# A change to a kernel

A Trainium2 kernel in Tile. Each change is traced through the code before it is run; then its result is given, and at the end why.

## The inputs

From the reference program:

~~~python
D_MODEL = 1024
BATCH = 1
SEQ = 1024
DEPTH = 1
D_MIX = D_MODEL
D_A = D_MIX // 2
D_B = D_MIX - D_A
HEADS_A = 4
HEAD_DIM_A = D_A // HEADS_A
HEADS_B = 8
CHUNK = 128
CONV_B_WIDTH = 31
D_FF = 2816
CONV_F_WIDTH = 3
D_IN = 2 * D_A + 2 * D_B
LN_EPS = 1e-5
DEEPNORM_ALPHA = (2.0 * DEPTH) ** 0.25
DEEPNORM_BETA = (8.0 * DEPTH) ** -0.25
kernel_name = "hybrid_sgu_conformer_convffn_deepnorm"
_first_inputs = setup_inputs
_narrow_inputs = setup_inputs
~~~

The reference program's inputs, by name, type and shape:

~~~text
x: float32 [1, 1024, 1024]
w_in: float32 [1024, 2048]
b_in: float32 [2048]
ln_a_g: float32 [4, 128]
ln_a_b: float32 [4, 128]
w_spatial: float32 [4, 128, 128]
b_spatial: float32 [4, 128]
conv_b_w: float32 [31, 512]
conv_b_b: float32 [512]
ln_b_g: float32 [512]
ln_b_b: float32 [512]
w_out: float32 [1024, 1024]
b_out: float32 [1024]
ln1_g: float32 [1024]
ln1_b: float32 [1024]
w_up: float32 [1024, 5632]
conv_f_w: float32 [3, 5632]
conv_f_b: float32 [5632]
w_down: float32 [2816, 1024]
ln2_g: float32 [1024]
ln2_b: float32 [1024]
~~~

## The kernel

This version passes the check below. Parts that the changes do not touch are left out, as marked.

~~~python
import numpy as np
import concourse.bacc as bacc
import concourse.bass as bass
import concourse.tile as tile
from concourse import mybir
from concourse.bass_utils import run_bass_kernel_spmd
from concourse.masks import make_identity
F32 = mybir.dt.float32
F32R = mybir.dt.float32r
AF = mybir.ActivationFunctionType
ALU = mybir.AluOpType
PSUM = bass.MemoryType.PSUM
P = 128
D = 1024
S = 1024
KT = D // P
NF = 22
KW = 31
PAD = KW - 1
EPS = 1e-5
ALPHA = 2.0 ** 0.25
NP = NF // 2
NOFF = 6
PRIO = 400
UA = 4
MORE = 24
FILL = 17
C_BIN = 0
C_LAG = C_BIN + 16
C_LAB = C_LAG + 4
C_CBW = C_LAB + 4
C_CBB = C_CBW + 4 * KW
C_LBG = C_CBB + 4
C_LBB = C_LBG + 4
C_CFW = C_LBB + 4
C_CFB = C_CFW + 2 * NF * 3
C_END = C_CFB + 2 * NF
def build(tc, xT, x, w_in, w_out, w_up, w_down, cvec, wsT, rows, bsp, out):
    nc = tc.nc
    ts = lambda i, n: slice(i * n, (i + 1) * n)
    with tc.tile_pool(name="const", bufs=1) as cp, tc.tile_pool(name="w", bufs=1) as wp, tc.tile_pool(
        name="a", bufs=16
    ) as ap_, tc.tile_pool(name="b", bufs=16) as bp, tc.tile_pool(name="raw", bufs=6) as rawp, tc.tile_pool(
        name="xr", bufs=8
    ) as xp, tc.tile_pool(name="r", bufs=3) as rp, tc.tile_pool(
        name="st", bufs=3
    ) as stp, tc.tile_pool(name="mm", bufs=2, space=PSUM) as mmp, tc.tile_pool(
        name="d", bufs=1, space=bass.MemoryType.DRAM
    ) as dp:
        cv = cp.tile([P, C_END], F32, name="cv")
        ident = cp.tile([P, P], F32, name="ident")
        def col(i):
            return cv[:, i : i + 1]
        def A(dt, name, shape=(P, 1024)):
            return ap_.tile(list(shape), dt, tag="A", name=name)
        def load(src, name):
            t = rawp.tile([P, 1024], F32, tag="raw", name=name)
            nc.sync.dma_start(t, src)
            return t
        last_pool = [None]
        def split(raw, hi, lo, hi_eng, lo_eng):
            if hi_eng is nc.scalar:
                nc.scalar.copy(hi, raw)
            else:
                hi_eng.tensor_copy(hi, raw)
            lo_eng.tensor_tensor(out=lo, in0=raw, in1=hi.bitcast(F32), op=ALU.subtract)
            if lo_eng is nc.gpsimd:
                last_pool[0] = nc.cur_bb.bb.instructions[-1]
        def wsplit(raw, name, lo_eng=None):
            hi = wp.tile([P, 1024], F32R, tag="whi", name=f"{name}h", bufs=2)
            lo = wp.tile([P, 1024], F32R, tag="wlo", name=f"{name}l", bufs=2)
            split(raw, hi, lo, nc.scalar, lo_eng or nc.gpsimd)
            return hi, lo
        epst = cp.tile([P, 1], F32, name="epst")
        x1d, xb, braw = {}, {}, []
        def xop(name, pool=None):
            if pool is None:
                return [[A(F32R, f"{name}{q}{i}", (P, 2, 512)) for i in range(2)] for q in "hl"]
            return [
                [pool.tile([P, 2, 512], F32R, tag="B", name=f"{name}{q}{i}") for i in range(2)] for q in "hl"
            ]
        def rstd_row(mv, name, shift):
            ve = stp.tile([P, 4], F32, tag="row", name=f"row{name}", bufs=4)
            hv, sd, y, t = (ve[:, i : i + 1] for i in range(4))
            v = nc.vector
            nc.scalar.activation(sd, mv[:, 1:2], AF.Sqrt, bias=epst)
            v.tensor_scalar(out=hv, in0=mv[:, 1:2], scalar1=-0.5, scalar2=-0.5 * EPS, op0=ALU.mult, op1=ALU.add)
            v.reciprocal(y, sd)
            v.scalar_tensor_tensor(out=t, in0=y, scalar=hv, in1=y, op0=ALU.mult, op1=ALU.mult)
            v.scalar_tensor_tensor(out=y, in0=t, scalar=1.5, in1=y, op0=ALU.add, op1=ALU.mult)
            if not shift:
                return y, None
            v.scalar_tensor_tensor(out=sd, in0=mv[:, 0:1], scalar=-1.0, in1=y, op0=ALU.mult, op1=ALU.mult)
            return y, sd
        def rstd(var, mu, n, name):
            hv, y, t, nb = (
                stp.tile([P, n], F32, tag=f"{q}{n}", name=f"{q}{name}", bufs=2) for q in ("hv", "y", "t", "nb")
# ... lines 98 to 107 left out
        with tc.tile_pool(name="ps", bufs=2, space=PSUM) as psp:
            def misc(name, shape=(P, 512)):
                return psp.tile(list(shape), F32, tag="misc", name=name)
# ... lines 111 to 113 left out
            warm = rawp.tile([P, 1024], F32, tag="raw", name="warm")
            warmr = wp.tile([P, 1024], F32R, tag="whi", name="warmr", bufs=2)
            nc.vector.memset(warm[:, 0:512], 0.0)
            nc.vector.tensor_copy(warmr[:, 0:512], warm[:, 0:512])
            wps = psp.tile([P, 512], F32, tag="cacc", name="warmps")
            for _ in range(6):
                nc.tensor.matmul(wps, warmr[:, 0:P], warmr[:, 0:512], start=True, stop=True)
            def raw_w(i):
                w_raw[i] = rawp.tile([P, 1024], F32, tag="raw", name=f"wr{i}")
                w_hl[i] = (
                    wp.tile([P, 1024], F32R, tag="whi", name=f"w{i}h", bufs=2),
                    wp.tile([P, 1024], F32R, tag="wlo", name=f"w{i}l", bufs=2),
                )
            def part_w(i, a, b, eng):
                nc.sync.dma_start(w_raw[i][:, a:b], w_in[order[i]][:, a:b])
                split(w_raw[i][:, a:b], w_hl[i][0][:, a:b], w_hl[i][1][:, a:b], nc.scalar, eng)
            def part_x(k, a, b):
                if a == 0:
                    xraw[k] = A(F32, f"xraw{k}")
                    xhi[k] = bp.tile([P, 1024], F32R, tag="B", name=f"xhi{k}")
                    xlo[k] = bp.tile([P, 1024], F32R, tag="B", name=f"xlo{k}")
                nc.sync.dma_start(xraw[k][:, a:b], xT[k][:, a:b])
                split(xraw[k][:, a:b], xhi[k][:, a:b], xlo[k][:, a:b], nc.scalar, nc.vector)
# ... lines 137 to 152 left out
            for j in range(4):
                t = xp.tile([P, PAD + S], F32, tag="x", name=f"ybin{j}")
                nc.gpsimd.memset(t[:, 0:PAD], 0.0)
                ybin.append(t)
            wraw = rp.tile([P, 2, 4, P], F32, tag="R", name="wsraw")
            whl = rp.tile([P, 2, 4, P], F32R, tag="R", name="wshl")
            ones = cp.tile([P, P], F32, name="ones")
            onesr = cp.tile([P, P], F32R, name="onesr")
            def spatial_setup():
# ... lines 162 to 174 left out
                for h in range(4):
# ... lines 176 to 178 left out
                    )
            def mm_steps(ps, w, ks, rhs_hi, rhs_lo, halves=(0, 1)):
                hi, lo = w
                for k in ks:
                    for wt, xt, first in ((hi, rhs_hi, True), (hi, rhs_lo, False), (lo, rhs_hi, False)):
                        for hf in halves:
                            nc.tensor.matmul(
                                ps[hf] if isinstance(ps, list) else ps[:, ts(hf, 512)], wt[:, ts(k, P)], xt(k, hf),
                                start=first and k == 0, stop=(not first) and wt is lo and k == KT - 1,
                            )
# ... lines 189 to 191 left out
            def conv_part(j, hf):
                xin, off = ybin[j], hf * 512
                n = next(i for i, p in enumerate(pairs) if (j, hf) in p)
                if n not in ptile:
                    ptile[n] = [
                        xp.tile([P, 1054], F32, tag="x", name=f"part{n}_{i}")[:, 0:1024].rearrange(
# ... lines 198 to 214 left out
            def conv(j, hf):
                xin, off = ybin[j], hf * 512
                acc = psp.tile([P, 512], F32, tag="cacc", name=f"acc{j}_{hf}")
# ... lines 218 to 252 left out
            def fill(n):
                for _ in range(min(n, left[0])):
                    if not next(queue, False):
                        break
                    left[0] -= 1
            yb_hl = {}
            def ln_b(hf):
                assert all((j, hf) in done for j in range(4))
                xn = []
                for c in range(2):
                    if hf == 0:
                        xn.append(A(F32, f"xn{hf}_{c}", (P, 2, 512)))
                    else:
                        xn.append(wp.tile([P, 2, 512], F32, tag=("whi", "wlo")[c], name=f"xn{hf}_{c}", bufs=2))
                xn = [xn[c // 2][:, c % 2] for c in range(4)]
                st = stp.tile([P, 4, 6], F32, tag="bst", name=f"bst{hf}")
                mv = stp.tile([P, 4, 2], F32, tag="bmv", name=f"bmv{hf}")
# ... lines 270 to 294 left out
            def sgu_norm(hs):
                st = stp.tile([P, 16, 6], F32, tag="ast", name=f"ast{hs[0]}", bufs=1)
                mv = stp.tile([P, 16, 2], F32, tag="amv", name=f"amv{hs[0]}", bufs=1)
# ... lines 298 to 347 left out
            def glu(j, pg, pa):
                sg = A(F32, f"sg{j}")
                nc.scalar.activation(sg, pg, AF.Sigmoid, bias=col(C_BIN + 12 + j))
                for i, p in enumerate(pa if isinstance(pa, list) else [pa]):
                    n = 512 if isinstance(pa, list) else 1024
                    nc.vector.scalar_tensor_tensor(
                        out=ybin[j][:, PAD + i * n : PAD + (i + 1) * n], in0=p, scalar=col(C_BIN + 8 + j),
                        in1=sg[:, ts(i, n)], op0=ALU.add, op1=ALU.mult,
                    )
            def prefetch(i):
                if i < 16:
                    w_raw[i] = load(w_in[order[i]], f"wr{i}")
            def presplit(i):
                if i < 16:
                    w_hl[i] = wsplit(w_raw[i], f"w{i}")
            pss = {}
            pss[0] = mmp.tile([P, 1024], F32, tag="mm", name="ps0")
# ... lines 365 to 378 left out
            for i in range(2, 16):
# ... lines 380 to 382 left out
                ps = mmp.tile([P, 1024], F32, tag="mm", name=f"ps{i}")
# ... lines 384 to 406 left out
                else:
                    h = ct
                    with tc.high_priority(offset=PRIO):
                        if h < UA:
                            us[h] = A(F32, f"u{h}")
                        else:
                            us[h] = xp.tile([P, PAD + S], F32, tag="x", name=f"u{h}")[:, 0:1024]
# ... lines 414 to 430 left out
            def load_wo(k, lo_eng):
                raw = load(w_out[k], f"wor{k}")
                if k == korder[0]:
                    wo[k] = wsplit(raw, f"wo{k}", lo_eng)
                    return
                hi = bp.tile([P, 1024], F32R, tag="B", name=f"woh{k}")
                lo = bp.tile([P, 1024], F32R, tag="B", name=f"wol{k}")
                split(raw, hi, lo, nc.scalar, lo_eng)
                wo[k] = (hi, lo)
# ... lines 440 to 451 left out
            brow = rp.tile([P, 1024], F32, tag="R", name="brow")
# ... lines 453 to 455 left out
            def load_res(s):
                t = xp.tile([P, PAD + S], F32, tag="x", name=f"xres{s}")
                nc.sync.dma_start(t[:, 0:1024], x[s])
                with tc.issue_after(last_pool[0]):
                    nc.gpsimd.tensor_tensor(out=t[:, 0:1024], in0=t[:, 0:1024], in1=brow, op=ALU.add)
                xs_[s] = t[:, 0:1024]
            for s in range(4):
                load_res(s)
            g1 = rp.tile([P, 1024], F32, tag="R", name="g1row")
            b1 = rp.tile([P, 1024], F32, tag="R", name="b1row")
            nc.sync.dma_start(g1, rows[1:2].broadcast_to([P, 1024]))
            nc.sync.dma_start(b1, rows[2:3].broadcast_to([P, 1024]))
            def ytile(k, s):
                j, hf, so = k % 4, s // 4, s % 4
                if k < 4:
                    return [t[:, j % 2, ts(so, P)] for t in ya_hl[j // 2, hf]]
                return [t[j // 2][:, j % 2, ts(so, P)] for t in yb_hl[hf]]
            def out_steps(po, s, k, first, last):
                yh, yl = ytile(k, s)
                wh, wl = wo[k]
                for i, (a, b) in enumerate(((yh, wh), (yh, wl), (yl, wh))):
                    for hf in range(2):
                        nc.tensor.matmul(
                            po[:, ts(hf, 512)], a, b[:, ts(hf, 512)], start=first and i == 0, stop=last and i == 2
                        )
            def ln_rows(t, ps, name, shift=True):
                st = stp.tile([P, 2, 6], F32, tag="lst", name=f"lst{name}")
                mv = stp.tile([P, 2], F32, tag="lmv", name=f"lmv{name}")
                nc.vector.scalar_tensor_tensor(out=t, in0=t, scalar=ALPHA, in1=ps, op0=ALU.mult, op1=ALU.add)
                for i in range(2):
                    nc.vector.bn_stats(st[:, i], t[:, ts(i, 512)])
                nc.vector.bn_aggr(mv, st)
                return (*rstd_row(mv, name, shift), mv[:, 0:1])
# ... lines 489 to 501 left out
            def keep_x1(s):
                x1d[s] = dp.tile([P, D], F32, name=f"x1d{s}")
                nc.sync.dma_start(x1d[s], xs_[s])
            def x1_T(s):
                so = s % 4
                if so == 0:
                    xb[0, 0], xb[1, 0] = xop("b11"), xop("b21")
                    braw.extend(rawp.tile([P, 2, 512], F32, tag="raw", name=f"braw{i}") for i in range(2))
                t = xs_[s]
                for g in range(2):
                    tp = psp.tile([P, 4, P], F32, tag=("misc", "cacc")[g], name=f"x1t{s}_{g}")
# ... lines 513 to 522 left out
            for s in range(2):
                po[s] = mmp.tile([P, 1024], F32, tag="mm", name=f"po{s}")
            for n, k in enumerate(korder):
                for s in range(2):
                    out_steps(po[s], s, k, n == 0, n == KT - 1)
            with tc.high_priority(offset=PRIO):
                for _ in lnb1:
                    pass
            for s in range(2):
                ln1(s, po[s])
            for s in range(2, 8):
                if s >= 4:
                    load_res(s)
                po[s] = mmp.tile([P, 1024], F32, tag="mm", name=f"po{s}")
                for n, k in enumerate(korder):
                    out_steps(po[s], s, k, n == 0, n == KT - 1)
                    if s >= 4 and n == 3:
                        x1_T(s - 4)
                ln1(s, po[s])
            up0 = []
            for i in range(2):
                up0.append(wsplit(load(w_up[i * NF], f"ur{i}"), f"u{i}"))
        hd = {}
        ups, uw = {}, {}
        def unit_ps(f, pool, tag):
            ups[f] = [pool.tile([P, 1024], F32, tag=tag, name=f"up{q}{f}", bufs=2) for q in "gv"]
        def prod(out, w, x, first, last):
            for k in range(4):
                for i, (a, b) in enumerate(((0, 0), (0, 1), (1, 0))):
                    nc.tensor.matmul(
                        out, w[a][:, ts(k, P)], x[b][k // 2][:, k % 2],
                        start=first and k == 0 and i == 0, stop=last and k == 3 and i == 2,
                        skip_group_check=True,
                    )
        def conv3(ct, ps, c, halves=((0, 1024),)):
            w = lambda k: col(C_CFW + 3 * ct + k)
            for a, b in halves:
                nc.scalar.activation(c[:, a:b], ps[:, a:b], AF.Identity, bias=col(C_CFB + ct), scale=w(2))
                for k, sh in ((1, 1), (0, 2)):
                    o = max(a, sh)
                    nc.vector.scalar_tensor_tensor(
                        out=c[:, o:b], in0=ps[:, o - sh : b - sh], scalar=w(k), in1=c[:, o:b], op0=ALU.mult,
                        op1=ALU.add,
                    )
        def gate_tile(f, halves=((0, 1024),)):
            cg = rp.tile([P, 1024], F32, tag="R", name=f"cg{f}")
            conv3(f, ups[f][0], cg, halves)
            nc.scalar.activation(cg, cg, AF.Silu)
            return cg
        def value_tile(f, cg, halves=((0, 1024),)):
            cval = rp.tile([P, 1024], F32, tag="R", name=f"cv{f}")
            conv3(NF + f, ups[f][1], cval, halves)
            nc.vector.tensor_tensor(out=cg, in0=cg, in1=cval, op=ALU.mult)
            hd[f] = dp.tile([P, S], F32, name=f"hd{f}")
            nc.sync.dma_start(hd[f], cg)
        raws = {}
        def xt(name):
            return xp.tile([P, PAD + S], F32, tag="x", name=name)[:, 0:1024]
        def load_unit(f):
            if f < NF:
                raws[f] = []
                for i in range(2):
                    t = xt(f"ur{f}_{i}")
                    nc.sync.dma_start(t, w_up[f + i * NF])
                    raws[f].append(t)
        def op_tile(name, n):
            if n % 2:
                t = wp.tile([P, 1024], F32R, tag=("whi", "wlo")[n // 2 % 2], name=name, bufs=2)
            else:
                t = A(F32R, name)
            return t[:, 0:512], t[:, 512:1024]
        nop = [0]
        def split_op(raw, name):
            hi, lo = op_tile(name, nop[0])
            nop[0] += 1
            split(raw, hi, lo, nc.scalar, nc.gpsimd)
            return hi, lo
        def prep_unit(f):
            if f >= NF:
                return
            (g, v), tt = raws[f], nc.vector.tensor_tensor
            a11, a12, a21, a22 = g[:, 0:512], g[:, 512:1024], v[:, 0:512], v[:, 512:1024]
            sa, sb = xt(f"sa{f}"), xt(f"sb{f}")
            s1, s2, s3, s4 = sa[:, 0:512], sa[:, 512:1024], sb[:, 0:512], sb[:, 512:1024]
            w = uw[f] = {}
            w[1] = split_op(a11, f"wa{f}")
            w[2] = split_op(a12, f"wb{f}")
            tt(out=s1, in0=a21, in1=a22, op=ALU.add)
            tt(out=s2, in0=s1, in1=a11, op=ALU.subtract)
            w[6] = split_op(s2, f"ws2{f}")
            w[5] = split_op(s1, f"ws1{f}")
            tt(out=s3, in0=a11, in1=a21, op=ALU.subtract)
            w[7] = split_op(s3, f"ws3{f}")
            tt(out=s4, in0=a12, in1=s2, op=ALU.subtract)
            w[3] = split_op(s4, f"ws4{f}")
            w[4] = split_op(a22, f"wd{f}")
        def unit(f):
            z, y = ups[f][0][:, 0:512], ups[f][0][:, 512:1024]
            x, w22 = ups[f][1][:, 0:512], ups[f][1][:, 512:1024]
            w = uw[f]
            sa = rawp.tile([P, 1024], F32, tag="raw", name=f"pa{f}")
            sb = rawp.tile([P, 1024], F32, tag="raw", name=f"pb{f}")
            p1, u2, p5 = sa[:, 0:512], sa[:, 512:1024], sb[:, 0:512]
            v = nc.vector.tensor_tensor
            prod(x, w[1], xb[0, 0], True, False)
            prod(z, w[2], xb[1, 0], True, True)
            nc.scalar.copy(p1, x)
            prod(x, w[6], xt_[2], False, False)
            v(out=z, in0=z, in1=p1, op=ALU.add)
            prod(y, w[5], xt_[1], True, False)
            nc.scalar.copy(u2, x)
            prod(x, w[7], xt_[3], False, False)
            nc.scalar.copy(p5, y)
            prod(y, w[3], xb[1, 1], False, True)
            v(out=w22, in0=x, in1=p5, op=ALU.add)
            v(out=y, in0=y, in1=u2, op=ALU.add)
            prod(x, w[4], xt_[4], False, True)
        xt_ = {}
        with tc.tile_pool(name="tx", bufs=2, space=PSUM) as txp:
# ... lines 642 to 644 left out
            def x1_T2(s):
# ... lines 646 to 648 left out
                for g in range(2):
                    tp = txp.tile([P, 4, P], F32, tag=f"tx{g}", name=f"x1u{s}_{g}")
                    for c in range(4):
                        nc.tensor.transpose(tp[:, c], t[:, ts(g * 4 + c, P)], ident)
                    for i in range(2):
                        split(
                            tp[:, 2 * i : 2 * i + 2], xb[g, 1][0][i][:, :, sl], xb[g, 1][1][i][:, :, sl],
                            nc.scalar, nc.vector,
                        )
                    tps.append(tp)
                return tps
            def x1_sums(s, tps):
                sl = ts(s % 4, P)
                ta, tb = (xt(f"tq{s}_{i}").rearrange("p (a c d) -> p a c d", a=2, c=4) for i in range(2))
                t1, t2, t3, t4 = ta[:, 0], ta[:, 1], tb[:, 0], tb[:, 1]
                tt = nc.vector.tensor_tensor
                for i in range(2):
                    q = slice(2 * i, 2 * i + 2)
                    raw = braw[i][:, :, sl]
                    tt(out=t1[:, q], in0=tps[0][:, q], in1=raw, op=ALU.subtract)
                    tt(out=t2[:, q], in0=tps[1][:, q], in1=t1[:, q], op=ALU.subtract)
                    tt(out=t3[:, q], in0=t2[:, q], in1=raw, op=ALU.subtract)
                    tt(out=t4[:, q], in0=xb[1, 0][0][i][:, :, sl].bitcast(F32), in1=t2[:, q], op=ALU.subtract)
                    tt(out=t4[:, q], in0=t4[:, q], in1=xb[1, 0][1][i][:, :, sl].bitcast(F32), op=ALU.add)
                for n, t in ((2, t2), (1, t1), (3, t3), (4, t4)):
                    for i in range(2):
                        split(
                            t[:, 2 * i : 2 * i + 2], xt_[n][0][i][:, :, sl], xt_[n][1][i][:, :, sl],
                            nc.scalar, nc.gpsimd,
                        )
            unit_ps(0, mmp, "mm")
            def first_steps(q, hf, ks):
                for k in ks:
                    for n, (a, b) in enumerate(((0, 0), (0, 1), (1, 0))):
                        nc.tensor.matmul(
                            ups[0][q][:, ts(hf, 512)], up0[q][a][:, ts(k, P)], xb[k // 4, hf][b][k % 4 // 2][:, k % 2],
                            start=k == 0 and n == 0, stop=k == KT - 1 and n == 2,
                        )
            load_unit(1)
            tps = {}
            for q in range(2):
                for k in range(KT):
                    first_steps(q, 0, [k])
                    if q == 0 and k in (0, 2, 4):
                        tps[4 + k // 2] = x1_T2(4 + k // 2)
                        x1_sums(4 + k // 2, tps[4 + k // 2])
                    if q == 1 and k == 5:
                        tps[7] = x1_T2(7)
                        x1_sums(7, tps[7])
            for q in range(2):
                first_steps(q, 1, range(KT))
            prep_unit(1)
            hv = ((0, 512), (512, 1024))
            value_tile(0, gate_tile(0, hv), hv)
        wops, hops, xr_, wsum = {}, {}, {}, {}
        blocks = [
            ((2, 3), (0,)), ((0, 1), (0, 1)), ((2, 3), (1, 2)), ((0, 1), (2, 3)), ((2, 3), (3, 4)), ((0, 1), (4, 5)),
            ((2, 3), (5, 6)), ((0, 1), (6, 7)), ((2, 3), (7, 8)), ((0, 1), (8,)),
        ] + [((p,), (9, 10)) for p in (0, 1, 2, 3)]
        def sum_prep(kp):
            w0, w1 = (load(w_down[2 * kp + i], f"dq{i}_{kp}") for i in range(2))
            tt = nc.vector.tensor_tensor
            b11, b12, b21, b22 = w0[:, 0:512], w0[:, 512:1024], w1[:, 0:512], w1[:, 512:1024]
            tt(out=b11, in0=b12, in1=b11, op=ALU.subtract)
            tt(out=b12, in0=b22, in1=b12, op=ALU.subtract)
            tt(out=b22, in0=b22, in1=b11, op=ALU.subtract)
            tt(out=b21, in0=b21, in1=b22, op=ALU.subtract)
            wsum[kp] = []
            for i, w in enumerate((w0, w1)):
                hi = rawp.tile([P, 1024], F32R, tag="raw", name=f"dsh{i}_{kp}")
                lo = w.bitcast(F32R)
                split(w, hi, lo, nc.scalar, nc.gpsimd)
                for q, t in (("h", hi), ("l", lo)):
                    d = dp.tile([P, 1024], F32, name=f"ds{q}{i}_{kp}")
                    nc.sync.dma_start(d, t.bitcast(F32))
                    wsum[kp].append(d)
        def wop_prep(kp):
            ops = []
            for i, d in enumerate(wsum[kp]):
                t = A(F32R, f"ds{kp}_{i}")
                nc.sync.dma_start(t.bitcast(F32), d)
                ops.append((t[:, 0:512], t[:, 512:1024]))
            b0 = rawp.tile([P, 512], F32, tag="raw", name=f"db0_{kp}")
            nc.sync.dma_start(b0, w_down[2 * kp][:, 0:512])
            b1 = load(w_down[2 * kp + 1], f"db1_{kp}")
            h0 = A(F32R, f"dh0_{kp}", (P, 2, 512))
            split(b0, h0[:, 0], h0[:, 1], nc.scalar, nc.gpsimd)
            if kp % 3 == 2:
                h1, l1 = (bp.tile([P, 1024], F32R, tag="B", name=f"d{q}1_{kp}") for q in "hl")
            else:
                h1, l1 = (wp.tile([P, 1024], F32R, tag=f"w{q}", name=f"d{q[0]}1_{kp}", bufs=2) for q in ("hi", "lo"))
            split(b1, h1, l1, nc.scalar, nc.gpsimd)
            (t1h, t3h), (t1l, t3l), (t4h, t2h), (t4l, t2l) = ops
            wops[kp] = {
                1: (h0[:, 0], h0[:, 1]), 2: (h1[:, 0:512], l1[:, 0:512]), 3: (h1[:, 512:1024], l1[:, 512:1024]),
                5: (t1h, t1l), 6: (t2h, t2l), 7: (t3h, t3l), 4: (t4h, t4l),
            }
        hset = {}
        def hop_prep(n):
            pairs_, ks = blocks[n]
            c0 = pairs_[0] // 2 * 256
            nk = len(ks)
            raw = []
            for i in range(2):
                t = rawp.tile([P, 2, nk, 256], F32, tag="raw", name=f"hr{n}_{i}")
                for j, kp in enumerate(ks):
                    nc.sync.dma_start(
                        t[:, :, j], hd[2 * kp + i].rearrange("p (m c) -> p m c", m=2)[:, :, c0 : c0 + 256]
                    )
                raw.append(t)
            a11, a21, a12, a22 = raw[0][:, 0], raw[0][:, 1], raw[1][:, 0], raw[1][:, 1]
            ss = [rawp.tile([P, 2, nk, 256], F32, tag="raw", name=f"hs{n}_{i}") for i in range(2)]
            s1, s2, s4 = ss[0][:, 0], ss[0][:, 1], ss[1][:, 0]
            tt = nc.vector.tensor_tensor
            tt(out=s1, in0=a21, in1=a22, op=ALU.add)
            tt(out=a21, in0=a11, in1=a21, op=ALU.subtract)
            tt(out=s2, in0=s1, in1=a11, op=ALU.subtract)
            tt(out=s4, in0=a12, in1=s2, op=ALU.subtract)
            op = lambda q: bp.tile([P, 2, nk, 256], F32R, tag="B", name=f"ho{n}_{q}")
            o = [op(i) for i in range(7)]
            split(raw[0], o[0], o[1], nc.scalar, nc.gpsimd)
            split(raw[1], o[2], o[3], nc.scalar, nc.gpsimd)
            split(ss[0], o[4], o[5], nc.scalar, nc.gpsimd)
            split(s4, o[6][:, 0], o[6][:, 1], nc.scalar, nc.gpsimd)
            return {
                1: (o[0][:, 0], o[1][:, 0]), 7: (o[0][:, 1], o[1][:, 1]), 2: (o[2][:, 0], o[3][:, 0]),
                4: (o[2][:, 1], o[3][:, 1]), 5: (o[4][:, 0], o[5][:, 0]), 6: (o[4][:, 1], o[5][:, 1]),
                3: (o[6][:, 0], o[6][:, 1]),
            }
        def down_prep(n):
            for kp in blocks[n][1]:
                if kp not in wops:
                    wop_prep(kp)
            key = (blocks[n][0][0] // 2, blocks[n][1])
            if key not in hset:
                hset[key] = hop_prep(n)
            hops[n] = hset[key]
        def load_x1(s):
            xr_[s] = xt(f"x1r{s}")
            nc.sync.dma_start(xr_[s], x1d[s])
        with tc.tile_pool(name="un", bufs=2, space=PSUM) as unp:
            for f in range(1, NF):
                unit_ps(f, *((unp, "un") if f % 2 else (mmp, "mm")))
                load_unit(f + 1)
                unit(f)
                prep_unit(f + 1)
                for kp in range(NP):
                    if 2 + kp * 9 // 5 == f:
                        sum_prep(kp)
                if f == NF - 1:
                    down_prep(0)
                    for t in (2, 6, 3, 7, 0, 4, 1, 5):
                        load_x1(t)
                    down_prep(1)
                value_tile(f, gate_tile(f))
        with tc.tile_pool(name="dn", bufs=4, space=PSUM) as dnp:
            g2 = rp.tile([P, 1024], F32, tag="R", name="g2row")
            b2 = rp.tile([P, 1024], F32, tag="R", name="b2row")
            nc.sync.dma_start(g2, rows[3:4].broadcast_to([P, 1024]))
            nc.sync.dma_start(b2, rows[4:5].broadcast_to([P, 1024]))
            xy = [mmp.tile([P, 1024], F32, tag="mm", name=f"xy{i}") for i in range(2)]
            zs, zused, touched = {}, set(), set()
            def down_prod(bank, n, ks, q, j, first, last):
                for i, kp in enumerate(ks):
                    for c, (a, b) in enumerate(((0, 0), (0, 1), (1, 0))):
                        nc.tensor.matmul(
                            bank, hops[n][q][a][:, i, ts(j, P)], wops[kp][q][b],
                            start=first and i == 0 and c == 0, stop=last and i == len(ks) - 1 and c == 2,
                            skip_group_check=True,
                        )
            def accum(bank, s, hf, out=None):
                dst = xr_[s][:, ts(hf, 512)]
                if (s, hf) in touched:
                    nc.vector.tensor_tensor(out=dst if out is None else out, in0=bank, in1=dst, op=ALU.add)
                else:
                    touched.add((s, hf))
                    nc.vector.scalar_tensor_tensor(out=dst, in0=dst, scalar=ALPHA, in1=bank, op0=ALU.mult, op1=ALU.add)
            def step(n, q, i):
                pairs_, ks = blocks[n]
                p = pairs_[i]
                b = xy[p % 2]
                x, y = b[:, 0:512], b[:, 512:1024]
                j = p % 2
                end = n == len(blocks) - 1
                if q == 2:
                    if p not in zs:
                        zs[p] = dnp.tile([P, 512], F32, tag="dn", name=f"z{p}")
                    fin = ks[-1] == NP - 1
                    down_prod(zs[p], n, ks, 2, j, p not in zused, fin)
                    zused.add(p)
                    if fin:
                        accum(zs[p], p, 0)
                    return
                down_prod(y if q in (5, 3) else x, n, ks, q, j, q in (1, 5), q in (4, 3))
                if q == 1:
                    accum(x, p, 0)
                if q == 6:
                    accum(x, p, 1)
                if q == 5:
                    accum(y, p + 4, 1)
                if q == 3:
                    accum(y, p, 1)
                if q == 7:
                    accum(x, p + 4, 1, y if end else None)
                if q == 4:
                    accum(x, p + 4, 0, x if end else None)
            def stats(s, srcs):
                st = stp.tile([P, 2, 6], F32, tag="fst", name=f"fst{s}")
                mv = stp.tile([P, 2], F32, tag="lmv", name=f"fmv{s}")
                for hf in range(2):
                    nc.vector.bn_stats(st[:, hf], srcs[hf])
                nc.vector.bn_aggr(mv, st)
                return mv
            def finish(s):
                t = xr_[s]
                mv = stats(s, [t[:, ts(hf, 512)] for hf in range(2)])
                r, nb = rstd_row(mv, f"l2_{s}", True)
                cuts = [(0, 512), (512, 1024)] if s == 3 else [(0, 1024)]
                for a, b in cuts:
                    nc.scalar.activation(t[:, a:b], t[:, a:b], AF.Identity, bias=nb, scale=r)
                    nc.gpsimd.tensor_tensor(out=t[:, a:b], in0=t[:, a:b], in1=g2[:, a:b], op=ALU.mult)
                    nc.gpsimd.tensor_tensor(out=t[:, a:b], in0=t[:, a:b], in1=b2[:, a:b], op=ALU.add)
                    nc.sync.dma_start(out[s][:, a:b], t[:, a:b])
            def finish_last(s, srcs):
                t = xr_[s]
                mv = stats(s, srcs)
                r, _ = rstd_row(mv, f"l2_{s}", False)
                for hf in range(2):
                    nc.vector.scalar_tensor_tensor(
                        out=srcs[hf], in0=srcs[hf], scalar=mv[:, 0:1], in1=g2[:, ts(hf, 512)], op0=ALU.subtract,
                        op1=ALU.mult,
                    )
                for hf in range(2):
                    nc.vector.scalar_tensor_tensor(
                        out=t[:, ts(hf, 512)], in0=srcs[hf], scalar=r, in1=b2[:, ts(hf, 512)], op0=ALU.mult, op1=ALU.add
                    )
                    nc.sync.dma_start(out[s][:, ts(hf, 512)], t[:, ts(hf, 512)])
            for n, (pairs_, ks) in enumerate(blocks):
                if n + 1 < len(blocks):
                    down_prep(n + 1)
                if len(pairs_) == 2:
                    seq = "1a1b5a5b6a6b7a7b3a3b4a4b2a2b" if n == 0 else "1a1b2a2b6a6b5a5b7a7b3a4a4b3b"
                else:
                    seq = "1a5a6a3a7a2a4a"
                for q, i in zip(seq[0::2], seq[1::2]):
                    step(n, int(q), "ab".index(i))
                if ks[-1] == NP - 1:
                    p = pairs_[0]
                    finish(p)
                    if n < len(blocks) - 1:
                        finish(p + 4)
                    else:
                        finish_last(p + 4, [xy[p % 2][:, ts(hf, 512)] for hf in range(2)])
def kernel(**inputs):
    a = {n: np.asarray(v, np.float32) for n, v in inputs.items()}
    c = np.ascontiguousarray
    def cols(v):
        return v.reshape(-1, P).T
    cvec = np.concatenate(
        [
            cols(a["b_in"]),
            cols(a["ln_a_g"]),
            cols(a["ln_a_b"]),
            a["conv_b_w"].reshape(KW, 4, P).transpose(2, 1, 0).reshape(P, 4 * KW),
            cols(a["conv_b_b"]),
            cols(a["ln_b_g"]),
            cols(a["ln_b_b"]),
            a["conv_f_w"].reshape(3, 2 * NF, P).transpose(2, 1, 0).reshape(P, 6 * NF),
            cols(a["conv_f_b"]),
        ],
        axis=1,
    )
    x = a["x"].reshape(S, D)
    arrays = {
        "xT": c(x.T).reshape(KT, P, S),
        "x": c(x).reshape(KT, P, D),
        "w_in": c(a["w_in"].reshape(KT, P, 16, P).transpose(2, 1, 0, 3)).reshape(16, P, 1024),
        "w_out": c(a["w_out"]).reshape(KT, P, D),
        "w_up": c(a["w_up"].reshape(KT, P, 2 * NF, P).transpose(2, 1, 0, 3)).reshape(2 * NF, P, 1024),
        "w_down": c(a["w_down"]).reshape(NF, P, D),
        "cvec": c(cvec),
        "wsT": c(a["w_spatial"].transpose(2, 0, 1)),
        "rows": np.stack([a["b_out"], a["ln1_g"], a["ln1_b"], a["ln2_g"], a["ln2_b"]]),
        "bsp": c(a["b_spatial"]).reshape(1, 512),
    }
    nc = bacc.Bacc("TRN2", target_bir_lowering=False, num_devices=1, dynamic_dma_scratch_size=1024)
    aps = [nc.dram_tensor(f"in_{n}", v.shape, F32, kind="ExternalInput").ap() for n, v in arrays.items()]
    out = nc.dram_tensor("out_y", (KT, P, D), F32, kind="ExternalOutput").ap()
    with tile.TileContext(nc, schedule_with_timeline_sim=True) as tc:
        build(tc, *aps, out)
    r = run_bass_kernel_spmd(nc, [{f"in_{n}": v for n, v in arrays.items()}], core_ids=[0])
    return r.results[0]["out_y"].reshape(1, S, D)
~~~

## The check

Each version is built for the chip and then run in the instruction-level simulator with its race detector on. The run must end, and the outputs must be finite and agree with the reference within bounds. A version can fail by a data race, a semaphore race, a deadlock, NaN or inf, wrong values, a read of memory that it has not written, or a refusal by the build. The simulator fills memory that was never written with NaN and refuses most reads of bytes that still belong to an earlier tile. Tile gives a tile its slot at its first write; tiles of one tag take their slots in the order in which the code first writes them, while other ready work may be reordered; a deadlock over slots is found when the kernel is built. The race detector takes semaphore waits and drains, with what follows from them, as order. Queue order serves between TensorE's matmuls and transposes, except in the row-tile case below; on another engine it does not order a compute instruction's write after an earlier compute instruction's read, whatever the distance. It also counts as data races, when nothing orders them, two engines on one PSUM bank and 32-partition quadrant, reads included; two matmuls from different row tiles of one tiling mode into one bank and quadrant; and two Pool instructions in which different Q7 cores both read or both write the same 16 partitions, the cores being counted from each operand's start partition. A wait on an engine's compute instruction covers its earlier compute instructions. Most reads of SBUF or PSUM bytes last written under another tensor's name are refused, padding included.

## Change 1, to the kernel above

~~~diff
--- before.py
+++ after.py
@@ -573,9 +573,10 @@
             cval = rp.tile([P, 1024], F32, tag="R", name=f"cv{f}")
             conv3(NF + f, ups[f][1], cval, halves)
             nc.vector.tensor_tensor(out=cg, in0=cg, in1=cval, op=ALU.mult)
+            last_mul[0] = nc.cur_bb.bb.instructions[-1]
             hd[f] = dp.tile([P, S], F32, name=f"hd{f}")
             nc.sync.dma_start(hd[f], cg)
-        raws = {}
+        raws, last_mul = {}, [None]
         def xt(name):
             return xp.tile([P, PAD + S], F32, tag="x", name=name)[:, 0:1024]
         def load_unit(f):
@@ -700,19 +701,24 @@
             prep_unit(1)
             hv = ((0, 512), (512, 1024))
             value_tile(0, gate_tile(0, hv), hv)
-        wops, hops, xr_, wsum = {}, {}, {}, {}
+        wops, hops, xr_, wsum, draw, hraw, hset = {}, {}, {}, {}, {}, {}, {}
         blocks = [
             ((2, 3), (0,)), ((0, 1), (0, 1)), ((2, 3), (1, 2)), ((0, 1), (2, 3)), ((2, 3), (3, 4)), ((0, 1), (4, 5)),
             ((2, 3), (5, 6)), ((0, 1), (6, 7)), ((2, 3), (7, 8)), ((0, 1), (8,)),
-        ] + [((p,), (9, 10)) for p in (0, 1, 2, 3)]
+        ] + [((p,), (9, 10)) for p in range(4)]
+        sum_at = {2 + kp * 17 // 10: kp for kp in range(NP)}
+        def sum_load(kp):
+            with tc.high_priority(offset=PRIO):
+                draw[kp] = [load(w_down[2 * kp + i], f"dq{i}_{kp}") for i in range(2)]
         def sum_prep(kp):
-            w0, w1 = (load(w_down[2 * kp + i], f"dq{i}_{kp}") for i in range(2))
+            w0, w1 = draw[kp]
             tt = nc.vector.tensor_tensor
             b11, b12, b21, b22 = w0[:, 0:512], w0[:, 512:1024], w1[:, 0:512], w1[:, 512:1024]
-            tt(out=b11, in0=b12, in1=b11, op=ALU.subtract)
-            tt(out=b12, in0=b22, in1=b12, op=ALU.subtract)
-            tt(out=b22, in0=b22, in1=b11, op=ALU.subtract)
-            tt(out=b21, in0=b21, in1=b22, op=ALU.subtract)
+            with tc.issue_after(last_mul[0]):
+                tt(out=b11, in0=b12, in1=b11, op=ALU.subtract)
+                tt(out=b12, in0=b22, in1=b12, op=ALU.subtract)
+                tt(out=b22, in0=b22, in1=b11, op=ALU.subtract)
+                tt(out=b21, in0=b21, in1=b22, op=ALU.subtract)
             wsum[kp] = []
             for i, w in enumerate((w0, w1)):
                 hi = rawp.tile([P, 1024], F32R, tag="raw", name=f"dsh{i}_{kp}")
@@ -724,51 +730,53 @@
                     wsum[kp].append(d)
         def wop_prep(kp):
             ops = []
+            h0 = A(F32R, f"dh0_{kp}", (P, 2, 512))
+            if kp % 3 == 2:
+                h1, l1 = (bp.tile([P, 1024], F32R, tag="B", name=f"d{q}1_{kp}") for q in "hl")
+            else:
+                h1, l1 = (wp.tile([P, 1024], F32R, tag=f"w{q}", name=f"d{q[0]}1_{kp}", bufs=2) for q in ("hi", "lo"))
+            b0 = rawp.tile([P, 512], F32, tag="raw", name=f"db0_{kp}")
+            nc.sync.dma_start(b0, w_down[2 * kp][:, 0:512])
+            b1 = load(w_down[2 * kp + 1], f"db1_{kp}")
             for i, d in enumerate(wsum[kp]):
                 t = A(F32R, f"ds{kp}_{i}")
                 nc.sync.dma_start(t.bitcast(F32), d)
                 ops.append((t[:, 0:512], t[:, 512:1024]))
-            b0 = rawp.tile([P, 512], F32, tag="raw", name=f"db0_{kp}")
-            nc.sync.dma_start(b0, w_down[2 * kp][:, 0:512])
-            b1 = load(w_down[2 * kp + 1], f"db1_{kp}")
-            h0 = A(F32R, f"dh0_{kp}", (P, 2, 512))
             split(b0, h0[:, 0], h0[:, 1], nc.scalar, nc.gpsimd)
-            if kp % 3 == 2:
-                h1, l1 = (bp.tile([P, 1024], F32R, tag="B", name=f"d{q}1_{kp}") for q in "hl")
-            else:
-                h1, l1 = (wp.tile([P, 1024], F32R, tag=f"w{q}", name=f"d{q[0]}1_{kp}", bufs=2) for q in ("hi", "lo"))
             split(b1, h1, l1, nc.scalar, nc.gpsimd)
             (t1h, t3h), (t1l, t3l), (t4h, t2h), (t4l, t2l) = ops
             wops[kp] = {
                 1: (h0[:, 0], h0[:, 1]), 2: (h1[:, 0:512], l1[:, 0:512]), 3: (h1[:, 512:1024], l1[:, 512:1024]),
                 5: (t1h, t1l), 6: (t2h, t2l), 7: (t3h, t3l), 4: (t4h, t4l),
             }
-        hset = {}
-        def hop_prep(n):
+        key = lambda n: (blocks[n][0][0] // 2, blocks[n][1])
+        def hop_load(n):
+            if n >= len(blocks) or key(n) in hraw:
+                return
             pairs_, ks = blocks[n]
-            c0 = pairs_[0] // 2 * 256
-            nk = len(ks)
-            raw = []
+            c0, nk = pairs_[0] // 2 * 256, len(ks)
+            hraw[key(n)] = []
             for i in range(2):
                 t = rawp.tile([P, 2, nk, 256], F32, tag="raw", name=f"hr{n}_{i}")
                 for j, kp in enumerate(ks):
                     nc.sync.dma_start(
                         t[:, :, j], hd[2 * kp + i].rearrange("p (m c) -> p m c", m=2)[:, :, c0 : c0 + 256]
                     )
-                raw.append(t)
+                hraw[key(n)].append(t)
+        def hop_prep(n):
+            raw, nk = hraw[key(n)], len(blocks[n][1])
             a11, a21, a12, a22 = raw[0][:, 0], raw[0][:, 1], raw[1][:, 0], raw[1][:, 1]
-            ss = [rawp.tile([P, 2, nk, 256], F32, tag="raw", name=f"hs{n}_{i}") for i in range(2)]
+            o = [bp.tile([P, 2, nk, 256], F32R, tag="B", name=f"ho{n}_{i}") for i in range(7)]
+            ss = [rp.tile([P, 2 - i, nk, 256], F32, tag="R", name=f"hs{n}_{i}") for i in range(2)]
             s1, s2, s4 = ss[0][:, 0], ss[0][:, 1], ss[1][:, 0]
             tt = nc.vector.tensor_tensor
             tt(out=s1, in0=a21, in1=a22, op=ALU.add)
             tt(out=a21, in0=a11, in1=a21, op=ALU.subtract)
             tt(out=s2, in0=s1, in1=a11, op=ALU.subtract)
             tt(out=s4, in0=a12, in1=s2, op=ALU.subtract)
-            op = lambda q: bp.tile([P, 2, nk, 256], F32R, tag="B", name=f"ho{n}_{q}")
-            o = [op(i) for i in range(7)]
             split(raw[0], o[0], o[1], nc.scalar, nc.gpsimd)
+            split(ss[0], o[4], o[5], nc.scalar, nc.gpsimd)
             split(raw[1], o[2], o[3], nc.scalar, nc.gpsimd)
-            split(ss[0], o[4], o[5], nc.scalar, nc.gpsimd)
             split(s4, o[6][:, 0], o[6][:, 1], nc.scalar, nc.gpsimd)
             return {
                 1: (o[0][:, 0], o[1][:, 0]), 7: (o[0][:, 1], o[1][:, 1]), 2: (o[2][:, 0], o[3][:, 0]),
@@ -776,13 +784,14 @@
                 3: (o[6][:, 0], o[6][:, 1]),
             }
         def down_prep(n):
+            if n >= len(blocks):
+                return
             for kp in blocks[n][1]:
                 if kp not in wops:
                     wop_prep(kp)
-            key = (blocks[n][0][0] // 2, blocks[n][1])
-            if key not in hset:
-                hset[key] = hop_prep(n)
-            hops[n] = hset[key]
+            if key(n) not in hset:
+                hset[key(n)] = hop_prep(n)
+            hops[n] = hset[key(n)]
         def load_x1(s):
             xr_[s] = xt(f"x1r{s}")
             nc.sync.dma_start(xr_[s], x1d[s])
@@ -791,10 +800,14 @@
                 unit_ps(f, *((unp, "un") if f % 2 else (mmp, "mm")))
                 load_unit(f + 1)
                 unit(f)
+                if f in sum_at:
+                    sum_load(sum_at[f])
+                if f == NF - 1:
+                    hop_load(0)
+                    hop_load(1)
                 prep_unit(f + 1)
-                for kp in range(NP):
-                    if 2 + kp * 9 // 5 == f:
-                        sum_prep(kp)
+                if f - 1 in sum_at:
+                    sum_prep(sum_at[f - 1])
                 if f == NF - 1:
                     down_prep(0)
                     for t in (2, 6, 3, 7, 0, 4, 1, 5):
@@ -802,13 +815,10 @@
                     down_prep(1)
                 value_tile(f, gate_tile(f))
         with tc.tile_pool(name="dn", bufs=4, space=PSUM) as dnp:
-            g2 = rp.tile([P, 1024], F32, tag="R", name="g2row")
-            b2 = rp.tile([P, 1024], F32, tag="R", name="b2row")
-            nc.sync.dma_start(g2, rows[3:4].broadcast_to([P, 1024]))
-            nc.sync.dma_start(b2, rows[4:5].broadcast_to([P, 1024]))
             xy = [mmp.tile([P, 1024], F32, tag="mm", name=f"xy{i}") for i in range(2)]
-            zs, zused, touched = {}, set(), set()
-            def down_prod(bank, n, ks, q, j, first, last):
+            zs, touched, sums = {}, set(), {}
+            def down_prod(bank, n, q, j, first, last):
+                ks = blocks[n][1]
                 for i, kp in enumerate(ks):
                     for c, (a, b) in enumerate(((0, 0), (0, 1), (1, 0))):
                         nc.tensor.matmul(
@@ -816,30 +826,33 @@
                             start=first and i == 0 and c == 0, stop=last and i == len(ks) - 1 and c == 2,
                             skip_group_check=True,
                         )
-            def accum(bank, s, hf, out=None):
+            def accum(bank, s, hf, sm=None, out=None):
                 dst = xr_[s][:, ts(hf, 512)]
-                if (s, hf) in touched:
+                first = (s, hf) not in touched
+                touched.add((s, hf))
+                if first or sm is not None:
+                    nc.vector.scalar_tensor_tensor(
+                        out=dst, in0=dst, scalar=ALPHA if first else 1.0, in1=bank, op0=ALU.mult, op1=ALU.add,
+                        **({} if sm is None else {"accum_out": sm}),
+                    )
+                else:
                     nc.vector.tensor_tensor(out=dst if out is None else out, in0=bank, in1=dst, op=ALU.add)
-                else:
-                    touched.add((s, hf))
-                    nc.vector.scalar_tensor_tensor(out=dst, in0=dst, scalar=ALPHA, in1=bank, op0=ALU.mult, op1=ALU.add)
             def step(n, q, i):
                 pairs_, ks = blocks[n]
                 p = pairs_[i]
                 b = xy[p % 2]
                 x, y = b[:, 0:512], b[:, 512:1024]
-                j = p % 2
-                end = n == len(blocks) - 1
+                fin, end = ks[-1] == NP - 1, n == len(blocks) - 1
+                sm = lambda k: sums[p][:, k : k + 1] if fin and not end else None
                 if q == 2:
-                    if p not in zs:
+                    first = p not in zs
+                    if first:
                         zs[p] = dnp.tile([P, 512], F32, tag="dn", name=f"z{p}")
-                    fin = ks[-1] == NP - 1
-                    down_prod(zs[p], n, ks, 2, j, p not in zused, fin)
-                    zused.add(p)
+                    down_prod(zs[p], n, 2, p % 2, first, fin)
                     if fin:
-                        accum(zs[p], p, 0)
+                        accum(zs[p], p, 0, None if end else sm(0))
                     return
-                down_prod(y if q in (5, 3) else x, n, ks, q, j, q in (1, 5), q in (4, 3))
+                down_prod(y if q in (5, 3) else x, n, q, p % 2, q in (1, 5), q in (4, 3))
                 if q == 1:
                     accum(x, p, 0)
                 if q == 6:
@@ -847,30 +860,63 @@
                 if q == 5:
                     accum(y, p + 4, 1)
                 if q == 3:
-                    accum(y, p, 1)
+                    accum(y, p, 1, sm(1))
                 if q == 7:
-                    accum(x, p + 4, 1, y if end else None)
+                    accum(x, p + 4, 1, sm(3), y if end else None)
                 if q == 4:
-                    accum(x, p + 4, 0, x if end else None)
-            def stats(s, srcs):
-                st = stp.tile([P, 2, 6], F32, tag="fst", name=f"fst{s}")
-                mv = stp.tile([P, 2], F32, tag="lmv", name=f"fmv{s}")
-                for hf in range(2):
-                    nc.vector.bn_stats(st[:, hf], srcs[hf])
-                nc.vector.bn_aggr(mv, st)
-                return mv
-            def finish(s):
+                    accum(x, p + 4, 0, sm(2), x if end else None)
+            def load_rows():
+                rows_ = [rp.tile([P, 1024], F32, tag="R", name=f"{q}2row") for q in "gb"]
+                for i, t in enumerate(rows_):
+                    nc.sync.dma_start(t, rows[3 + i : 4 + i].broadcast_to([P, 1024]))
+                return rows_
+            def affine(s, r, nb, cuts=((0, 1024),)):
                 t = xr_[s]
-                mv = stats(s, [t[:, ts(hf, 512)] for hf in range(2)])
-                r, nb = rstd_row(mv, f"l2_{s}", True)
-                cuts = [(0, 512), (512, 1024)] if s == 3 else [(0, 1024)]
                 for a, b in cuts:
                     nc.scalar.activation(t[:, a:b], t[:, a:b], AF.Identity, bias=nb, scale=r)
                     nc.gpsimd.tensor_tensor(out=t[:, a:b], in0=t[:, a:b], in1=g2[:, a:b], op=ALU.mult)
                     nc.gpsimd.tensor_tensor(out=t[:, a:b], in0=t[:, a:b], in1=b2[:, a:b], op=ALU.add)
                     nc.sync.dma_start(out[s][:, a:b], t[:, a:b])
-            def finish_last(s, srcs):
-                t = xr_[s]
+            def finish(p):
+                sm = sums[p].rearrange("p (s h) -> p s h", s=2)
+                v = nc.vector
+                mn, ve, hv, sd, y, t = (
+                    stp.tile([P, 2], F32, tag=f"fin{q}", name=f"fin{q}{p}", bufs=2) for q in range(6)
+                )
+                v.tensor_tensor(out=mn, in0=sm[:, :, 0], in1=sm[:, :, 1], op=ALU.add)
+                v.tensor_scalar(out=mn, in0=mn, scalar1=-1.0 / D, scalar2=None, op0=ALU.mult)
+                sq = rp.tile([P, 1024], F32, tag="R", name=f"sq{p}")
+                for i in range(2):
+                    nc.scalar.activation(
+                        sq, xr_[p + 4 * i], AF.Square, bias=mn[:, i : i + 1], accum_out=ve[:, i : i + 1]
+                    )
+                nc.scalar.activation(sd, ve, AF.Sqrt, bias=epst, scale=1.0 / D)
+                v.tensor_scalar(
+                    out=hv, in0=ve, scalar1=-0.5 / D, scalar2=-0.5 * EPS, op0=ALU.mult, op1=ALU.add
+                )
+                v.reciprocal(y, sd)
+                v.tensor_tensor(out=t, in0=y, in1=y, op=ALU.mult)
+                v.tensor_tensor(out=t, in0=t, in1=hv, op=ALU.mult)
+                v.scalar_tensor_tensor(out=y, in0=t, scalar=1.5, in1=y, op0=ALU.add, op1=ALU.mult)
+                v.tensor_tensor(out=t, in0=mn, in1=y, op=ALU.mult)
+                affine(p, y[:, 0:1], t[:, 0:1])
+                xt4 = xr_[p + 4]
+                v.scalar_tensor_tensor(out=xt4, in0=xt4, scalar=mn[:, 1:2], in1=g2, op0=ALU.add, op1=ALU.mult)
+                nc.scalar.activation(xt4, xt4, AF.Copy, scale=y[:, 1:2])
+                nc.gpsimd.tensor_tensor(out=xt4, in0=xt4, in1=b2, op=ALU.add)
+                nc.sync.dma_start(out[p + 4], xt4)
+            def stats(s, srcs):
+                st = stp.tile([P, 2, 6], F32, tag="fst", name=f"fst{s}")
+                mv = stp.tile([P, 2], F32, tag="lmv", name=f"fmv{s}")
+                for hf in (1, 0):
+                    nc.vector.bn_stats(st[:, hf], srcs[hf])
+                nc.vector.bn_aggr(mv, st)
+                return mv
+            def finish_last(p):
+                mv = stats(p, [xr_[p][:, ts(hf, 512)] for hf in range(2)])
+                affine(p, *rstd_row(mv, f"l2_{p}", True), ((0, 512), (512, 1024)))
+                s, t = p + 4, xr_[p + 4]
+                srcs = [xy[p % 2][:, ts(hf, 512)] for hf in range(2)]
                 mv = stats(s, srcs)
                 r, _ = rstd_row(mv, f"l2_{s}", False)
                 for hf in range(2):
@@ -884,21 +930,26 @@
                     )
                     nc.sync.dma_start(out[s][:, ts(hf, 512)], t[:, ts(hf, 512)])
             for n, (pairs_, ks) in enumerate(blocks):
-                if n + 1 < len(blocks):
-                    down_prep(n + 1)
-                if len(pairs_) == 2:
-                    seq = "1a1b5a5b6a6b7a7b3a3b4a4b2a2b" if n == 0 else "1a1b2a2b6a6b5a5b7a7b3a4a4b3b"
+                hop_load(n + 2)
+                down_prep(n + 1)
+                if n == len(blocks) - 5:
+                    g2, b2 = load_rows()
+                if n == 0:
+                    seq = "1a1b5a5b6a6b7a7b3a3b4a4b2a2b"
+                elif len(pairs_) == 2:
+                    seq = "1a1b2a2b6a6b5a5b7a7b3a4a4b3b"
+                elif n < len(blocks) - 1:
+                    seq = "1a5a6a3a7a2a4a"
                 else:
-                    seq = "1a5a6a3a7a2a4a"
+                    seq = "2a1a5a6a3a7a4a"
+                if ks[-1] == NP - 1:
+                    sums[pairs_[0]] = stp.tile([P, 4], F32, tag="fsm", name=f"fsm{n}")
                 for q, i in zip(seq[0::2], seq[1::2]):
                     step(n, int(q), "ab".index(i))
-                if ks[-1] == NP - 1:
-                    p = pairs_[0]
-                    finish(p)
-                    if n < len(blocks) - 1:
-                        finish(p + 4)
-                    else:
-                        finish_last(p + 4, [xy[p % 2][:, ts(hf, 512)] for hf in range(2)])
+                if n == len(blocks) - 1:
+                    finish_last(pairs_[0])
+                elif ks[-1] == NP - 1:
+                    finish(pairs_[0])
 def kernel(**inputs):
     a = {n: np.asarray(v, np.float32) for n, v in inputs.items()}
     c = np.ascontiguousarray
~~~

### Trace

1. Hunks in order, with what each touches.
 - `value_tile` stores its last multiply in `last_mul[0]`; `raws, last_mul = {}, [None]` creates the cell.
 - `sum_prep` splits into `sum_load` (tag "raw", high priority) and `sum_prep` (DVE subtracts under `tc.issue_after(last_mul[0])`); `sum_at` replaces the old unit schedule.
 - `wop_prep` only reorders its `tile()` calls and DMAs (tags "A", "B", "whi", "wlo", "raw").
 - `hop_prep` splits into `hop_load` (tag "raw") and `hop_prep`; the `ss` tiles move from `rawp` (6 slots) to `rp` tag "R" (3 slots), and two splits swap.
 - `down_prep` gains a bound and uses `key(n)`; the unit loop calls loads before preps.
 - `g2` and `b2` move from the head of the down phase into `load_rows()`, called at `n == len(blocks) - 5`, still tag "R".
 - `accum` gains `accum_out` into `sums[p]` (tag "fsm"); `finish` works on a pair with tags "fin0" to "fin5" and a scratch `sq` in tag "R"; `finish_last` takes p, and the final sequence moves q=2 first.

2. `last_mul`: could it be None or the wrong instruction at its first use? `sum_at` is {2:0, 3:1, 5:2, 7:3, 8:4, 10:5, 12:6, 13:7, 15:8, 17:9, 19:10}. All eleven keys are distinct. `sum_prep` runs at f-1 in `sum_at`, so first at f=3 and last at f=20. By f=3 `value_tile(2)` has stored its multiply. That multiply needs nothing from `sum_prep`, so the edge makes no cycle. Closed by `if f - 1 in sum_at`.

3. Tag "raw" in the unit loop, f=2 and f=3. First writes run pa2, pb2, dq0_0, dq1_0, pa3, pb3, dq0_1, dq1_1, dsh0_0, dsh1_0. At dsh0_0 four dq tiles are live, and pa3 and pb3 end with `unit(3)`, which waits on no dsh. Four plus two is six, equal to `bufs=6`. At f=21 hr0 and hr1 take four slots, with db0_0 and db1_0 taking those of pa21 and pb21 after the unit. These end at the splits, which need only "A", "whi", "wlo" and "B" slots freed by finished units. The count holds.

4. Tag "raw" in the down loop. At trip n, `hop_load(n + 2)` takes two, hr(n+1) holds two, and each weight prep takes two. That is six, with each pair ending at its splits. No cycle here.

5. Tags "B" and "A". `hop_prep` takes seven "B" tiles. Around block 2, ho1, ho2 and d2's two make 7+7+2 = 16, equal to `bufs=16`. d5, written at n=4, takes the place of d2's pair in the count, that pair being last read in block 3. "A" holds 4+1 tiles per kp; three kp live make 15 of 16. Both fit.

6. Tag "R" needs a written order, since `ss`, `sq`, `g2` and `b2` now share three slots with `cg` and `cval`. At f=21: hs0_0, hs0_1, hs1_0, hs1_1, cg21, cv21. Each hs pair ends at its splits, whose outputs are "B" tiles, so cg21 gets a slot afterwards. At n=1, hs2_0 and hs2_1 follow, and so on. While no `g2` or `b2` is live, two hs tiles fit in three slots.

7. The tail in numbers. `blocks` has ten pair blocks (0 to 9) and four single blocks 10 to 13 for p = 0, 1, 2, 3, so `len(blocks)` is 14 and `len(blocks) - 5` is 9.
 - n=9: `down_prep(10)` writes hs10_0 and hs10_1 under key (0, (9, 10)); then `g2, b2 = load_rows()` takes two "R" slots.
 - n=10: `down_prep(11)` finds key (0, (9, 10)) in `hset` and writes nothing. `finish(0)` writes `sq0` in the third slot, which its two Square activations then release.
 - n=11: `down_prep(12)` has key (1, (9, 10)), because `blocks[12][0][0] // 2` is 1. It is not in `hset`, so `hop_prep(12)` runs.

8. Can `hop_prep(12)` get its two "R" slots? It writes `ss[0]` first by `tt(out=s1, in0=a21, in1=a22, op=ALU.add)`, taking the slot that `sq0` left. It then writes `ss[1]` first by `tt(out=s4, in0=a12, in1=s2, op=ALU.subtract)`, where `s2 = ss[0][:, 1]`. The instruction that first writes hs12_1 therefore reads hs12_0, so hs12_0 cannot be released before hs12_1 has a slot. hs12_1 being half the size (`2 - i`) does not help: it still takes one of the tag's `bufs=3` slots.

9. Could `g2` or `b2` release instead? `affine` reads both, and it is called from `finish_last(pairs_[0])` at n=13; the two closing `scalar_tensor_tensor` loops read `g2` and `b2` again. Those reads follow block 13 through `accum`, and block 13's matmuls read `hops[13][q][a]`, the same set as `hops[12]` because both have key (1, (9, 10)), including `o[6]`, the split of s4. So s4 waits for a slot, g2 and b2 wait for block 13, and block 13 waits for s4. The cycle is closed.

10. Could reordering break the cycle? The "R" tiles are first written in code order: hs10_0, hs10_1, g2row, b2row, sq0, hs12_0, hs12_1. Both row loads therefore precede hs12_1 in every schedule, and no reader of them can all finish first. The old code kept `ss` in `rawp`, where g2 and b2 held nothing; three "R" slots were then enough for cg, cval and the rows.

11. Remaining places. In `accum`, in1 is the bank and dst is SBUF: one PSUM tensor input, as the Trainium skill on PSUM allows for VectorE. `sums[p]` columns 0 to 3 are each written once: q=2, 3, 4 and 7 at the final block of p; `finish` reads all four afterwards. The variance algebra matches: ve holds the sum of (x + mn)², mn is the negative mean, hv = -0.5·(var + EPS), and y is one Newton step. `affine` uses bias mn·y. For p+4 the order is (x + mn)·g2, then times y, then plus b2, which agrees.

12. Space: new small tags are six of [P,2] with two buffers and one of [P,4] with three, a few hundred bytes. The total cannot be formed, as parts are left out. The omitted bodies (conv, ln1, x1_T and others) precede this tail and do not alter its "R" count.

13. Forecast. One fault stands: at `hop_prep(12)` the tag "R" needs g2, b2, hs12_0 and hs12_1 together, four tiles in three slots, on every schedule. Nothing on the printed lines fails earlier. Tile should find the slot deadlock while it builds the kernel.

Verdict before the run: it deadlocks (chance of passing: 3 in 100).

### Result

The version deadlocked.

~~~text
DeadlockException: Deadlock detected!
Tile hs12_1_7557 (needed by I-7561, InstTensorTensor from kernel.py::776) is waiting for a slot of tag 'R' of pool 'r' (bufs=3); all of that tag's slots are held by b2row_7410, g2row_7409, hs12_0_7556.
If the tiles on a line above must be live at the same time, raise bufs= for their tag or give some of them another tag.
  line 988, in kernel: with tile.TileContext(nc, schedule_with_timeline_sim=True) as tc:
~~~

## Trying a fix

Step 8, with steps 9 and 10, found it: hs12_1 is the refused tile, and b2row, g2row and hs12_0 fill the three "R" slots. Only `hop_prep(12)` follows `load_rows`, so its sums go to "raw", where only hr12_0 and hr12_1 must still be live.

~~~diff
--- before.py
+++ after.py
@@ -768,5 +768,6 @@
             a11, a21, a12, a22 = raw[0][:, 0], raw[0][:, 1], raw[1][:, 0], raw[1][:, 1]
             o = [bp.tile([P, 2, nk, 256], F32R, tag="B", name=f"ho{n}_{i}") for i in range(7)]
-            ss = [rp.tile([P, 2 - i, nk, 256], F32, tag="R", name=f"hs{n}_{i}") for i in range(2)]
+            sp, tag = (rp, "R") if n < len(blocks) - 2 else (rawp, "raw")
+            ss = [sp.tile([P, 2 - i, nk, 256], F32, tag=tag, name=f"hs{n}_{i}") for i in range(2)]
             s1, s2, s4 = ss[0][:, 0], ss[0][:, 1], ss[1][:, 0]
             tt = nc.vector.tensor_tensor
~~~

After the rows load, "R" holds g2row, b2row and one of sq0, sq1, sq2 in turn. In "raw", hr12 and hs12 make four of six, since kp 9 and 10 were prepared at n=9 and `hop_load(13)` is a no-op. Sizes do not grow. The remaining risk is a fault behind the deadlock, chiefly in the new `accum_out` sums or the variance; their algebra looks right, so passing is likely. Chance of passing: 84 in 100.

The patched version passed the check.

The run confirms that the patched version builds and passes as a whole, `accum_out` included, though no hunk was tested alone; it was not run on a chip. The patch cures the fault by moving the one late scratch pair. It gives up a part of the change: for block 12 the sums are back in "raw", as in the old kernel. The printed code shows no other scratch pair written after the rows load.

## Why change 1 failed

The deciding rule is Tile's: a tag has only `bufs` slots, and a slot is held until its tile's last use. A scratch pair whose second tile is computed from its first needs two slots at once, so a three-slot tag cannot serve it beside two rows that wait for the same block's result. Before the change these lines were protected because the pair lived in the six-slot "raw" pool, apart from the rows.

On a chip. The build stops while the instructions are being ordered, so no program exists and nothing reaches a chip.

The trace in hindsight. The forecast was right, by the right cause: steps 7 to 10 decided it.

Step 3's "need only" leaves out "R" for the `hr` tiles: the sums that write `s1` and `s4` read them too, and each of the two needs an "R" slot. Step 4's terms do not hold at every trip n. At n = 0, 8 and 10 to 13 no `kp` is new, so no weight prep runs; at n = 9 `hop_load(11)` returns at once, while kp 9 and 10 are both new, so two preps take four slots beside the two of hr10. Six is still the peak.

Step 11's "each written once" is false for p = 3: in the last block `sm` gives None, so `sums[3]` is never written, and `finish` is not called for that p. Its "in1 is the bank" holds only in the `scalar_tensor_tensor` branch; in the other branch in0 is the bank, still one PSUM input.

The pass of the patched version shows that "A" and "B" fit, and that "raw" fits with block 12's two scratch tiles added to it.

To carry over. When scratch tiles move into a tag that also holds long-lived rows, count the slots at every trip that still writes scratch after the rows are loaded, including whether one scratch tile's first writer reads another.
